# A change to a kernel

A Trainium2 kernel in Tile. Each change is traced through the code before it is run; then its result is given, and at the end why.

## The inputs

From the reference program:

~~~python
D_MODEL = 1024
BATCH = 1
SEQ = 1024
DEPTH = 1
GRID_W = 64
MEM_LEN = 256
ML_HEADS = 4
ML_WIDTH = D_MODEL // 2
ML_DIM = ML_WIDTH // ML_HEADS
ML_CHUNK = 128
NA_HEADS = 8
NA_WIDTH = D_MODEL - ML_WIDTH
NA_DIM = NA_WIDTH // NA_HEADS
NA_ROWS = 8
NA_COLS = 16
XA_HEADS = 4
XA_DIM = D_MODEL // XA_HEADS
D_FF = 128 * ((8 * D_MODEL // 3 + 127) // 128)
IN_COLS = 4 * ML_WIDTH + 4 * ML_HEADS + 3 * NA_WIDTH
DN_ALPHA = (2.0 * DEPTH) ** 0.25
DN_BETA = (8.0 * DEPTH) ** -0.25
LN_EPS = 1e-5
kernel_name = "hybrid_mlstm_natten_encoder"
_drawn_inputs = setup_inputs
def setup_inputs(seed: int = 0) -> dict:
    key = jax.random.key(seed)
    ks = jax.random.split(key, 28)
    L = DEPTH
    nrm = lambda k, shape: jax.random.normal(k, shape, jnp.float32)
    fb = jnp.linspace(3.0, 6.0, ML_HEADS, dtype=jnp.float32)
    f_fwd = 4 * ML_WIDTH + ML_HEADS
    f_bwd = 4 * ML_WIDTH + 3 * ML_HEADS
    b_in = 0.02 * nrm(ks[5], (L, IN_COLS))
    b_in = b_in.at[:, f_fwd:f_fwd + ML_HEADS].add(fb).at[:, f_bwd:f_bwd + ML_HEADS].add(fb)
    return {
        'x': nrm(ks[0], (BATCH, SEQ, D_MODEL)),
        'mem': nrm(ks[1], (BATCH, MEM_LEN, D_MODEL)),
        'ln_in_w': 1.0 + 0.02 * nrm(ks[2], (D_MODEL,)),
        'ln_in_b': 0.02 * nrm(ks[3], (D_MODEL,)),
        'w_in': nrm(ks[4], (L, D_MODEL, IN_COLS)) * D_MODEL ** -0.5,
        'b_in': b_in,
        'ml_norm_w': 1.0 + 0.02 * nrm(ks[6], (L, ML_WIDTH)),
        'na_rpb': 0.02 * nrm(ks[7], (L, NA_HEADS, 2 * NA_ROWS - 1, 2 * NA_COLS - 1)),
        'w_mix_out': nrm(ks[8], (L, D_MODEL, D_MODEL)) * (D_MODEL ** -0.5 * DN_BETA),
        'b_mix_out': 0.02 * nrm(ks[9], (L, D_MODEL)),
        'ln1_w': 1.0 + 0.02 * nrm(ks[10], (L, D_MODEL)),
        'ln1_b': 0.02 * nrm(ks[11], (L, D_MODEL)),
        'w_xq': nrm(ks[12], (L, D_MODEL, D_MODEL)) * D_MODEL ** -0.5,
        'w_xkv': nrm(ks[13], (L, D_MODEL, 2 * D_MODEL)) * D_MODEL ** -0.5,
        'w_xo': nrm(ks[14], (L, D_MODEL, D_MODEL)) * (D_MODEL ** -0.5 * DN_BETA),
        'b_xo': 0.02 * nrm(ks[15], (L, D_MODEL)),
        'ln2_w': 1.0 + 0.02 * nrm(ks[16], (L, D_MODEL)),
        'ln2_b': 0.02 * nrm(ks[17], (L, D_MODEL)),
        'w_up': nrm(ks[18], (L, D_MODEL, 2 * D_FF)) * D_MODEL ** -0.5,
        'b_up': 0.02 * nrm(ks[19], (L, 2 * D_FF)),
        'w_dw': nrm(ks[20], (L, 3, 2 * D_FF)) * 3.0 ** -0.5,
        'b_dw': 0.02 * nrm(ks[21], (L, 2 * D_FF)),
        'w_down': nrm(ks[22], (L, D_FF, D_MODEL)) * (D_FF ** -0.5 * DN_BETA),
        'b_down': 0.02 * nrm(ks[23], (L, D_MODEL)),
        'ln3_w': 1.0 + 0.02 * nrm(ks[24], (L, D_MODEL)),
        'ln3_b': 0.02 * nrm(ks[25], (L, D_MODEL)),
    }
def setup_inputs(seed=0):
    import zlib
    import numpy as np
    out = dict(_drawn_inputs(seed))
    spreads = {}
    factors = {'ml_norm_w': 21.518,
     'na_rpb': 171.859,
     'b_mix_out': 11.62,
     'ln1_w': 2.793,
     'ln1_b': 2.737,
     'b_xo': 3.286,
     'ln2_w': 2.724,
     'ln2_b': 2.698,
     'b_up': 6.462,
     'b_dw': 6.243,
     'b_down': 13.011,
     'ln3_w': 23.203,
     'ln3_b': 22.851}
    for name, (base, spread) in spreads.items():
        noise = np.random.default_rng([zlib.crc32(name.encode()), seed]).standard_normal(out[name].shape)
        drawn = base * np.exp(spread * noise) if base else spread * noise
        out[name] = jnp.asarray(drawn.astype(out[name].dtype))
    for name, factor in factors.items():
        out[name] = (out[name] * factor).astype(out[name].dtype)
    return out
~~~

## The kernel

This version passes the check below. Parts that the changes do not touch are left out, as marked.

~~~python
from contextlib import ExitStack, nullcontext
from functools import partial
import concourse.bass as bass
import concourse.tile as tile
from concourse import mybir
from concourse._compat import with_exitstack
F32 = mybir.dt.float32
F32R = mybir.dt.float32r
BF = mybir.dt.bfloat16
AF = mybir.ActivationFunctionType
OP = mybir.AluOpType
PSUM = bass.MemoryType.PSUM
D = 1024
SEQ = 1024
MEM = 256
NT = 8
FF = 2816
NFF = FF // 128
ALPHA = 2.0 ** 0.25
EPS = 1e-5
WP = 1088
BIG = 1e30
def mix(tc, anchor, main, total, fill, ftotal, lag, start=None):
    done = fdone = 0.0
    anchor[0] = start
    names = []
    more = True
    for cost in main:
        done += cost
        names.append(anchor[0])
        at = names[-1 - lag] if len(names) > lag else None
        while more and fdone / ftotal < done / total and at is not None:
            with tc.issue_after(at.ins):
                c = next(fill, None)
            if c is None:
                more = False
            else:
                fdone += c
    run(fill)
def run(gen):
    for _ in gen:
        pass
@with_exitstack
def encoder(ctx, tc, I, out, dbg=None):
    nc = tc.nc
    V, A, G, T, S = nc.vector, nc.scalar, nc.gpsimd, nc.tensor, nc.sync
    dbg = dbg or {}
    anchor = [None]
    def bcast_row(ap, n, off=0):
        return bass.AP(tensor=ap.tensor, offset=ap.offset + off, ap=[[0, 128], [1, n]])
    consts = ctx.enter_context(tc.tile_pool(name="consts", bufs=1, reuse_waits="tile"))
    vecs = ctx.enter_context(tc.tile_pool(name="vecs", bufs=1, reuse_waits="tile"))
    wp = ctx.enter_context(tc.tile_pool(name="weights", bufs=1, reuse_waits="tile"))
    xp = ctx.enter_context(tc.tile_pool(name="acts", bufs=1, reuse_waits="tile"))
    dram = ctx.enter_context(tc.tile_pool(name="scratch", bufs=1, space=bass.MemoryType.DRAM))
    pp = ctx.enter_context(tc.tile_pool(name="psum", bufs=1, space=PSUM))
    NB = {"X": 2, "Y": 3, "Z": 1, "tp": 2}
    SET = dict(tk="X", cl="X", xk="X", xv="X", st="X", stb="Y", rb="Y", s="Y", G="Z", num="Y", o="X", S="Y", xq="X", pv="X",
               fill="Z", fill2="ZX", out="XXYYYZ", z="XXYYYZ", dn=["tp"])
    turn = {}
    def bank(name):
        turn[name] = turn.get(name, -1) + 1
        tag = SET[name][turn[name] % len(SET[name])]
        return pp.tile([128, 512], F32, name=name, tag=tag, bufs=NB[tag])
    def tbank():
        return pp.tile([128, 512], F32, name="tp", tag="tp", bufs=2).rearrange("p (k t) -> p k t", k=4)
    def dscratch(name, shape):
        return dram.tile(shape, F32, name=name)
# ... lines 69 to 80 left out
    ident = consts.tile([128, 128], F32, name="ident")
    G.memset(ident, 0.0)
    G.affine_select(ident, ident, pattern=[[-1, 128]], compare_op=OP.not_equal, fill=1.0, base=0,
                    channel_multiplier=1)
    mhalf = consts.tile([128, 4], F32, name="mhalf")
    V.memset(mhalf, -0.5)
    bcol = consts.tile([128, 16], F32, name="bcol")
    S.dma_start(bcol, I["b_col"])
    def vec(i, name):
        t = vecs.tile([128, D], F32, name=f"vec{i}", tag=f"vec{i}")
        S.dma_start(t, bcast_row(I[name], D))
        return t
    def wload(src, a, b, eng=None, raw=None):
        n = a * b
        if raw is None:
            raw = wp.tile([128, WP], F32, name="wraw", tag="wraw", bufs=2)
        hi = wp.tile([128, WP], F32R, name="whi", tag="whi", bufs=5)
        lo = wp.tile([128, WP], F32R, name="wlo", tag="wlo", bufs=5)
        r3 = raw[:, :n]
        S.dma_start(r3, src)
        A.activation(hi[:, :n], r3, AF.Copy)
        (eng or G).tensor_tensor(lo[:, :n], r3, hi[:, :n].bitcast(F32), OP.subtract)
        return (hi[:, :n].rearrange("p (a b) -> p a b", a=a), lo[:, :n].rearrange("p (a b) -> p a b", a=a))
    class Stream:
        def __init__(self, items, ahead, eng=(None,)):
            self.items, self.ahead, self.eng, self.got, self.n = items, ahead, eng, {}, 0
        def get(self, i):
            while self.n < min(len(self.items), i + 1 + self.ahead):
                self.got[self.n] = wload(*self.items[self.n], self.eng[self.n % len(self.eng)])
                self.n += 1
            return self.got.pop(i)
    def slot(tag):
        return (xp.tile([128, 4096], F32R, name=tag + "h", tag=tag + "h"),
                xp.tile([128, 4096], F32R, name=tag + "l", tag=tag + "l"))
    def half_view(s):
        return tuple(t.rearrange("p (k t) -> p k t", k=8) for t in s)
    def mm3(ps, lh, ll, rh, rl, first, last):
        T.matmul(ps, lh, rh, start=first, stop=False)
        T.matmul(ps, lh, rl, start=False, stop=False)
        return T.matmul(ps, ll, rh, start=False, stop=last)
    def split(hi, lo, src, scale=None):
        if scale is None:
            A.activation(hi, src, AF.Copy)
            V.tensor_tensor(lo, src, hi.bitcast(F32), OP.subtract)
    def ln_tile(r, w_t, b_t, small, late=False, hold=None):
        st = small.tile([128, 2, 6], F32, name="lnst", bufs=3)
# ... lines 127 to 129 left out
        mv = small.tile([128, 2], F32, name="lnmv", bufs=3)
        V.bn_aggr(mv, st)
        rs = small.tile([128, 2], F32, name="lnrs", bufs=3)
# ... lines 133 to 143 left out
    def to_T(h, dst, tt):
        dh, dl = dst[tt // 4]
        o = (tt % 4) * 128
        for q in range(2):
            pt = tbank()
            for k in range(4):
                T.transpose(pt[:, k, :], h[:, (4 * q + k) * 128:(4 * q + k + 1) * 128], ident)
            split(dh[:, 4 * q:4 * q + 4, o:o + 128], dl[:, 4 * q:4 * q + 4, o:o + 128], pt)
    with ExitStack() as ca:
        yml = None
        with ExitStack() as cm:
            ml = cm.enter_context(tc.tile_pool(name="ml", bufs=1, reuse_waits="tile"))
            Vh = [ml.tile([128, 4, 4, 129], F32, name=f"V{i}") for i in range(2)]
            smallA = cm.enter_context(tc.tile_pool(name="smallA", bufs=1, reuse_waits="tile"))
            gates = ml.tile([128, NT, 16], F32, name="gates")
            for v_ in Vh:
                V.memset(v_[:, :, :, 128:129], 1.0)
            def Vc(c):
                return Vh[c // 4][:, c % 4]
            x1, x2 = slot("X1"), slot("X2")
            xT = [half_view(x1), half_view(x2)]
            def tok(k, tt):
                h, l = xT[tt // 4]
                o = (tt % 4) * 128
                return h[:, k, o:o + 128], l[:, k, o:o + 128]
            with ExitStack() as c1:
                w1 = c1.enter_context(tc.tile_pool(name="w1", bufs=1, reuse_waits="tile"))
                ones = smallA.tile([128, 128], F32, name="ones")
# ... lines 172 to 178 left out
                def tok_chunk(c, tt, w):
# ... lines 180 to 192 left out
                    else:
                        e = w1.tile([128, 256], F32, name="ev", tag="ev", bufs=3)
# ... lines 195 to 203 left out
                def load_x(tt):
                    xs[tt] = w1.tile([128, D], F32, name="x", tag="x", bufs=4)
                    S.dma_start(xs[tt], I["x"][tt * 128:(tt + 1) * 128, :])
# ... lines 207 to 210 left out
                btok = w1.tile([128, 1552], F32, name="btok")
                S.dma_start(btok, bcast_row(I["b_tok"], 1552))
                w1_ = [ws.get(2), ws.get(3)]
                mlw = w1.tile([128, 512], F32, name="mlw")
                for tt in range(NT):
                    if tt + 2 < NT:
                        load_x(tt + 2)
                    if tt == 4:
                        S.dma_start(mlw, bcast_row(I["ml_norm_w"], 512))
                    x = xs[tt]
                    ln_tile(x, lnw, lnb, smallA, late=tt < 3)
# ... lines 222 to 235 left out
            mw = cm.enter_context(tc.tile_pool(name="mw", bufs=1, reuse_waits="tile"))
            qk = [[mw.tile([128, 4, 512], F32, name=f"{n}{i}") for n in "qk"] for i in range(2)]
            def qc(c):
                o = (c % 4) * 128
                return qk[c // 4][0][:, :, o:o + 128]
            def kc(c):
                o = (c % 4) * 128
                return qk[c // 4][1][:, :, o:o + 128]
            triU = smallA.tile([128, 128], F32, name="triU", tag="triU")
            triL = smallA.tile([128, 128], F32, name="triL", tag="triL")
# ... lines 246 to 249 left out
            def s64(name):
                return smallA.tile([128, 64], F32, name=name)
            a_sb, g_sb, ekw, dec, dmin = (s64(n) for n in ("a_sb", "g_sb", "ekw", "dec", "dmin"))
            def gate_gen():
# ... lines 254 to 256 left out
                def dv(t, d):
                    return t[:, d * 32:(d + 1) * 32].rearrange("p (c h) -> p c h", c=8)
# ... lines 259 to 271 left out
                aend = smallA.tile([1, 64], F32, name="aend")
# ... lines 273 to 279 left out
                cx = [smallA.tile([64, 256], F32, name=f"cx{i}") for i in range(2)]
# ... lines 281 to 284 left out
                for s in (1, 2, 4, 8, 16, 32, 64):
                    a_, b_ = cx[cur], cx[1 - cur]
                    V.tensor_tensor(b_[0:32, 64:192], a_[0:32, 64:192], a_[0:32, 64 - s:192 - s], OP.max)
                    V.tensor_tensor(b_[32:64, 64:192], a_[32:64, 64:192], a_[32:64, 64 + s:192 + s], OP.max)
                    cur = 1 - cur
                cmx = cx[cur]
                gm = smallA.tile([64, 1], F32, name="gm")
# ... lines 292 to 296 left out
                rows = smallA.tile([1, 3, 64], F32, name="rows")
# ... lines 298 to 300 left out
                def jv(ap, j):
                    v = bass.AP(tensor=ap.tensor, offset=ap.offset + j * 4, ap=[ap.ap[0], [60 - 8 * j, 2], [1, 4]])
                    return v
# ... lines 304 to 312 left out
                mcol = smallA.tile([64, 1], F32, name="mcol")
                V.tensor_copy(mcol, pb[:64, 128:129])
                Mr = smallA.tile([128, 128], F32, name="Mr", tag="triU")[:64]
                V.tensor_scalar(Mr, cmx[:, 64:192], mcol, None, op0=OP.max)
                S.dma_start(mrow_d, Mr)
                ir = smallA.tile([128, 128], F32, name="ir", tag="triL")[:64]
# ... lines 319 to 331 left out
            def k_weighted(c, d):
                pt = tbank()
                for h in range(4):
                    T.transpose(pt[:, h, :], kc(c)[:, h, :], ident)
                kw = mw.tile([128, 4, 128], F32, name="kw", tag="kw", bufs=2)
                for h in range(4):
                    k = d * 32 + c * 4 + h
                    A.activation(kw[:, h, :], pt[:, h, :], AF.Copy, scale=ekw[:, k:k + 1])
                return kw
            def state(c, d, kw, prev, new, name):
                for hp in range(2):
                    ps = bank(name)[:, :258].rearrange("p (h e) -> p h e", h=2)
                    for i in range(2):
                        anchor[0] = T.matmul(ps[:, i, :], kw[:, 2 * hp + i, :], Vc(c)[:, 2 * hp + i, :], start=True,
                                             stop=True)
                    for i in range(2):
# ... lines 348 to 355 left out
            def Cb(c, h):
                b = 4 * c + h
                return cbt[b // 7][:, b % 7 * 129:b % 7 * 129 + 129]
            def back_gen():
                for i in range(3):
                    cbt.append(vecs.tile([128, D], F32, name=f"vec{i}", tag=f"vec{i}"))
                cbt.append(mw.tile([128, 903], F32, name="cb3"))
                for c in range(7, 0, -1):
                    kw = k_weighted(c, 1)
                    yield
                    state(c, 1, kw, partial(Cb, c) if c < 7 else None, partial(Cb, c - 1), "stb")
                    yield
            pre = {}
            def prep(c):
                cs = slice(c * 128, (c + 1) * 128)
                mo = mw.tile([128, 512], F32, name="mo", tag="mo", bufs=2)
                Ev, Qv = (wp.tile([128, WP], F32R, name=t_, tag=t_, bufs=5).bitcast(F32)[:, :1024].rearrange(
                    "p (d h t) -> p d h t", d=2, h=4) for t_ in ("whi", "wlo"))
                Es, Qs = [], []
                for d in range(2):
                    k0 = d * 32 + c * 4
                    E = Ev[:, d]
                    S.dma_start(E, bcast_row(mrow_d, 512, k0 * 128).rearrange("p (h t) -> p h t", h=4))
                    for h in range(4):
                        A.activation(E[:, h, :], E[:, h, :], AF.Exp, scale=-1.0,
# ... lines 381 to 386 left out
                    if (d == 0 and c > 0) or (d == 1 and c < 7):
                        q2 = Qv[:, d]
                        S.dma_start(q2, bcast_row(irow_d, 512, k0 * 128).rearrange("p (h t) -> p h t", h=4))
                        G.tensor_tensor(q2, q2, qc(c), OP.mult)
                    Qs.append(q2)
                S.dma_start(mo, mo_d[cs, :])
                pre[c] = mo, Es, Qs
            def gram(c):
                pg_ = bank("G").rearrange("p (h t) -> p h t", h=4)
                for h in range(4):
                    T.matmul(pg_[:, h, :], kc(c)[:, h, :], qc(c)[:, h, :], start=True, stop=True)
                for E in pre[c][1]:
                    V.tensor_tensor(E, E, pg_, OP.mult)
            colw = Stream([(I["w_col"][i], 8, 128) for i in range(16)], 2)
            bsc = smallA.tile([128, 16], F32, name="bsc")
            sml = 128.0 ** -0.5
            V.tensor_copy(bsc, bcol)
            V.tensor_scalar(bsc[:, 4:8], bcol[:, 4:8], sml, None, op0=OP.mult)
            V.tensor_scalar(bsc[:, 8:12], bcol[:, 8:12], -0.125, None, op0=OP.mult)
            gg = gate_gen()
            bg = back_gen()
            next(gg)
            wc = {}
            n = 0
            todo = [(i, hf) for i in range(14) for hf in range(2)] + [(14, 1), (15, 1), (14, 0), (15, 0)]
            for i, hf in todo:
                    if i not in wc:
                        wc[i] = colw.get(i)
                    wh, wl = wc[i]
                    next(gg, None)
                    if n >= 17:
                        next(bg, None)
                    if n == 30:
                        prep(0)
                        gram(0)
                    n += 1
                    ps = bank("cl")
                    for k in range(8):
                        mm3(ps, wh[:, k, :], wl[:, k, :], xT[hf][0][:, k, :], xT[hf][1][:, k, :], k == 0, k == 7)
                    b = bsc[:, i:i + 1]
                    ts = slice(hf * 512, hf * 512 + 512)
                    if i < 4:
                        V.tensor_scalar(qk[hf][0][:, i, :], ps, b, None, op0=OP.add)
                    elif i < 8:
                        V.tensor_scalar(qk[hf][1][:, i - 4, :], ps, sml, b, op0=OP.mult, op1=OP.add)
                    else:
                        e = mw.tile([128, 512], F32, name="ev2", tag="ev2", bufs=2)
                        if i < 12:
                            V.tensor_scalar(e, ps, -0.125, b, op0=OP.mult, op1=OP.add)
                        else:
                            V.tensor_scalar(e, ps, b, None, op0=OP.add)
                        S.dma_start(nqk_d[i - 8, :, ts], e)
            yml = tuple(t.rearrange("p (k t) -> p k t", k=4) for t in slot("X1"))
            x2b = slot("X2")
            oraw = [x2b[0].bitcast(F32)[:, i * D:(i + 1) * D] for i in range(4)]
            memT_h = x2b[1][:, 0:2048].rearrange("p (k t) -> p k t", k=8)
            memT_l = x2b[1][:, 2048:4096].rearrange("p (k t) -> p k t", k=8)
            def mem_gen():
                for q in range(2):
                    raw = wp.tile([128, WP], F32, name="wraw", tag="wraw", bufs=2)
                    S.dma_start(raw[:, :1024], I["memT"][:, q * 1024:(q + 1) * 1024])
                    A.activation(x2b[1][:, q * 1024:(q + 1) * 1024], raw[:, :1024], AF.Copy)
                    V.tensor_tensor(x2b[1][:, 2048 + q * 1024:2048 + (q + 1) * 1024], raw[:, :1024],
                                    x2b[1][:, q * 1024:(q + 1) * 1024].bitcast(F32), OP.subtract)
                items = [(I["w_xk"][i], 8, 128) for i in range(8)]
                items += [(I["w_xv"][c, kh], 4, 256) for c in range(4) for kh in range(2)]
                ws = Stream(items, 2, (V, None))
                yield 0
                for i in range(8):
                    wh, wl = ws.get(i)
                    ps = bank("xk")[:, :256]
                    for k in range(8):
                        mm3(ps, wh[:, k, :], wl[:, k, :], memT_h[:, k, :], memT_l[:, k, :], k == 0, k == 7)
                    e = mw.tile([128, 512], F32, name="ev2", tag="ev2", bufs=2)
                    A.activation(e[:, :256], ps, AF.Copy)
                    S.dma_start(xk_d[i], e[:, :256])
                    yield 1
                for c in range(4):
                    w = [ws.get(8 + 2 * c), ws.get(9 + 2 * c)]
                    for mt in range(2):
                        ps = bank("xv")[:, :256]
                        for k in range(8):
                            wh, wl = w[k // 4]
                            mm3(ps, memT_h[:, k, mt * 128:(mt + 1) * 128], memT_l[:, k, mt * 128:(mt + 1) * 128],
                                wh[:, k % 4, :], wl[:, k % 4, :], k == 0, k == 7)
                        e = mw.tile([128, 512], F32, name="ev2", tag="ev2", bufs=2)
                        A.activation(e[:, :256], ps, AF.Copy)
                        S.dma_start(xv_d[mt * 128:(mt + 1) * 128, c * 256:(c + 1) * 256], e[:, :256])
                        yield 1
            def ml_gen():
                Cf = None
                kw = k_weighted(0, 0)
                for c in range(NT):
                    cs = slice(c * 128, (c + 1) * 128)
                    mo, Es, Qs = pre.pop(c)
                    if c < 7:
                        prep(c + 1)
                    yield 0
                    hm = mw.tile([128, 4, 128], F32, name="hm", tag="hm", bufs=2)
                    for d in range(2):
                        k0 = d * 32 + c * 4
                        Cs = Cf if d == 0 else partial(Cb, c)
                        for hp in range(2):
                            ps = bank("num")[:, :258].rearrange("p (h e) -> p h e", h=2)
                            for i in range(2):
                                h = 2 * hp + i
                                T.matmul(ps[:, i, :], Es[d][:, h, :], Vc(c)[:, h, :], start=True, stop=Qs[d] is None)
                                if Qs[d] is not None:
                                    anchor[0] = T.matmul(ps[:, i, :], Qs[d][:, h, :], Cs(h), start=False,
                                                         stop=True)
                            dn = mw.tile([128, 2], F32, name="dn", bufs=4)
                            V.scalar_tensor_tensor(dn, ps[:, :, 128], -1.0, dmin[:, k0 + 2 * hp:k0 + 2 * hp + 2],
                                                   op0=OP.mult, op1=OP.max)
                            V.tensor_tensor(dn, ps[:, :, 128], dn, OP.max)
                            V.reciprocal(dn, dn)
                            for i in range(2):
                                h = 2 * hp + i
                                if d == 0:
                                    A.activation(hm[:, h, :], ps[:, i, :128], AF.Copy, scale=dn[:, i:i + 1])
                                else:
                                    V.scalar_tensor_tensor(hm[:, h, :], ps[:, i, :128], dn[:, i:i + 1], hm[:, h, :],
                                                           op0=OP.mult, op1=OP.add)
                        yield 1.8
                    if c < 7:
                        Ct = mw.tile([128, 4, 129], F32, name="Cf", tag="Cf", bufs=2)
                        Cn = partial(lambda t_, h: t_[:, h, :], Ct)
                        state(c, 0, kw, Cf, Cn, "st")
                        Cf = Cn
                        gram(c + 1)
                        kw = k_weighted(c + 1, 0) if c < 6 else None
                    yield 2.3
                    st = mw.tile([128, 4, 6], F32, name="hst", bufs=2)
                    mv = mw.tile([128, 4, 2], F32, name="hmv", bufs=2)
                    for h in range(4):
                        V.bn_stats(st[:, h, :], hm[:, h, :])
                    for h in range(4):
                        V.bn_aggr(mv[:, h, :], st[:, h, :])
                    rs = mw.tile([128, 4], F32, name="hrs", bufs=2)
                    V.tensor_scalar(rs, mv[:, :, 1], EPS, None, op0=OP.add)
                    G.tensor_tensor(rs, rs, mhalf, OP.pow)
                    nb = mw.tile([128, 4], F32, name="hnb", bufs=2)
                    V.scalar_tensor_tensor(nb, mv[:, :, 0], -1.0, rs, op0=OP.mult, op1=OP.mult)
                    for h in range(4):
                        A.activation(hm[:, h, :], hm[:, h, :], AF.Identity, scale=rs[:, h:h + 1], bias=nb[:, h:h + 1])
                    V.tensor_tensor(hm, hm, mo.rearrange("p (h t) -> p h t", h=4), OP.mult)
                    pt = tbank()
                    for h in range(4):
                        T.transpose(pt[:, h, :], hm[:, h, :], ident)
                    split(yml[0][:, :, cs], yml[1][:, :, cs], pt)
                    yield 0.5
            mg = mem_gen()
            next(mg)
            mix(tc, anchor, ml_gen(), 48.3, mg, 14.5, 0)
        def out_w(wname, k0, engs=(None,) * 4, raws=(None,) * 4):
            return [wload(I[wname][(k0 + k) * 128:(k0 + k + 1) * 128, :], 1, 1024, engs[k], raws[k])
                    for k in range(4)]
        def out_half(w, y, res, dst, work, name, after=None, bias=None, rbufs=3, early=False):
            rs = {}
            def load_r(tt):
                if tt == 0 and early:
                    rs[tt] = wp.tile([128, WP], F32, name="wraw", tag="wraw", bufs=2)[:, :D]
                else:
                    rs[tt] = work.tile([128, D], F32, name="r", tag="r", bufs=rbufs)
                S.dma_start(rs[tt], res[tt * 128:(tt + 1) * 128, :])
            load_r(0)
            yield 0
            for tt in range(NT):
                if tt + 1 < NT:
                    load_r(tt + 1)
                r = rs.pop(tt)
                for ch in range(2):
                    ps = bank(name)
                    for k in range(4):
                        yh, yl = y(k, tt)
                        wh, wl = w[k]
                        cc = slice(ch * 512, ch * 512 + 512)
                        mm3(ps, yh, yl, wh[:, 0, cc], wl[:, 0, cc], k == 0, k == 3)
                    rc = r[:, ch * 512:ch * 512 + 512]
                    if bias is not None:
                        V.scalar_tensor_tensor(rc, rc, ALPHA, ps, op0=OP.mult, op1=OP.add)
                    else:
                        V.tensor_tensor(rc, ps, rc, OP.add)
                    yield 1
                if bias is not None:
                    G.tensor_tensor(r, r, bias, OP.add)
                if dst is not None:
                    S.dma_start(dst[tt * 128:(tt + 1) * 128, :], r)
                if after is not None:
                    yield from after(tt, r)
        wA = out_w("w_mix_out", 0, (V, None, V, None), oraw)
        yna = tuple(t.rearrange("p (k t) -> p k t", k=4) for t in slot("X2"))
        with ExitStack() as cn:
            nw = cn.enter_context(tc.tile_pool(name="nw", bufs=1, reuse_waits="tile"))
            masks = vecs.tile([128, D], F32, name="vec0", tag="vec0").bitcast(BF)[:, :1920]
            G.dma_start(masks, I["na_mask"])
            mo_ = {}
            o = 0
            for ct in range(3):
                for R in (8, 12):
                    mo_[ct, R] = masks[:, o:o + R * 32].rearrange("p (r c) -> p r c", c=32)
                    o += R * 32
            tabs = {}
            def tab_tiles(ct):
                for rt, R in ((0, 8), (1, 12), (3, 8)):
                    tabs[ct, rt] = nw.tile([128, R, 32], F32, name=f"tb{ct}_{rt}")
            def q_tiles(i):
                return tuple(nw.tile([128, 4, 128], F32R, name=f"qs{n}{i}") for n in "hl")
            tab_tiles(0)
            qs = [q_tiles(0)]
            tab_tiles(1)
            wide1 = nw.tile([128, 12, 48], F32, name="wide")
            tab_tiles(2)
            qs += [q_tiles(1), q_tiles(2)]
            for n_, w_, b_ in (("qr", 1024, 2), ("kr", 1024, 2), ("kh", 512, 2), ("kl", 512, 2), ("r", 1024, 2)):
                nw.tile([128, w_], F32, name=n_, tag=n_, bufs=b_)
            for a_, b_ in qs:
                V.memset(a_.bitcast(F32), 0.0)
                V.memset(b_.bitcast(F32), 0.0)
            CB = [0, 8, 24, 32]
            def na_gen():
                n = 0
                for p in range(4):
                    if p % 2:
                        wide = wide1
                    else:
                        wide = vecs.tile([128, D], F32, name="vec1", tag="vec1")[:, :576].rearrange(
                            "p (r c) -> p r c", r=12)
                    S.dma_start(wide, I["na_wide"][p])
                    if p == 0:
                        qr = vecs.tile([128, D], F32, name="vec2", tag="vec2").rearrange("p (r c) -> p r c", c=64)
                        kr = wp.tile([128, WP], F32, name="wraw", tag="wraw", bufs=2)[:, :D].rearrange(
                            "p (r c) -> p r c", c=64)
                    else:
                        qr = nw.tile([128, 16, 64], F32, name="qr", tag="qr", bufs=2)
                        kr = nw.tile([128, 16, 64], F32, name="kr", tag="kr", bufs=2)
                    S.dma_start(qr, nqk_d[p].rearrange("p (r c) -> p r c", c=64))
                    S.dma_start(kr, nqk_d[4 + p].rearrange("p (r c) -> p r c", c=64))
                    for cb in range(4):
                        ct = (0, 1, 1, 2)[cb]
                        k0 = CB[cb]
                        if cb != 2:
                            for rt, R, dk0 in ((0, 8, 4), (1, 12, 0), (3, 8, 0)):
                                tb = tabs[ct, rt]
                                x0 = (16, 8, 0)[ct]
                                G.tensor_tensor(tb, mo_[ct, R], wide[:, dk0:dk0 + R, x0:x0 + 32], OP.subtract)
                        qh, ql = qs[n % 3]
                        n += 1
                        for h in range(2):
                            hs = slice(h * 64, h * 64 + 64)
                            src = qr[hs, :, cb * 16:cb * 16 + 16].rearrange("p (g r) c -> p g r c", r=4)
                            oh = qh[hs, :, h * 64:h * 64 + 64].rearrange("p g (r c) -> p g r c", c=16)
                            ol = ql[hs, :, h * 64:h * 64 + 64].rearrange("p g (r c) -> p g r c", c=16)
                            A.activation(oh, src, AF.Copy)
                            (V if n < 3 else G).tensor_tensor(ol, src, oh.bitcast(F32), OP.subtract)
                        kh = nw.tile([128, 16, 32], F32R, name="kh", tag="kh", bufs=2)
                        kl = nw.tile([128, 16, 32], F32R, name="kl", tag="kl", bufs=2)
                        A.activation(kh, kr[:, :, k0:k0 + 32], AF.Copy)
                        (V if n < 3 else G).tensor_tensor(kl, kr[:, :, k0:k0 + 32], kh.bitcast(F32), OP.subtract)
                        vt = nw.tile([128, 4, 128], F32, name="vt", tag="vt", bufs=3)
                        for g in range(4):
                            S.dma_start(vt[:, g, :],
                                        bass.AP(tensor=nv_d.tensor, offset=nv_d.offset + (g * 256 + k0) * 512 + p * 128,
                                                ap=[[64 * 512, 4], [512, 32], [1, 128]]))
                        po = bank("o").rearrange("p (g t) -> p g t", g=4)
                        for g in range(4):
                            r0, R, rt = ((0, 8, 0), (0, 12, 1), (4, 12, 1), (8, 8, 3))[g]
                            nk = R * 32
                            ps = bank("S")[:, :nk]
                            mm3(ps, qh[:, g, :], ql[:, g, :], kh[:, r0:r0 + R, :].rearrange("p r c -> p (r c)"),
                                kl[:, r0:r0 + R, :].rearrange("p r c -> p (r c)"), True, True)
                            P = nw.tile([128, 384], F32, name="P", tag="P", bufs=5)
                            mn = nw.tile([128, 2], F32, name="mn", bufs=6)
                            V.tensor_tensor_reduce(P[:, :nk], ps, tabs[ct, rt].rearrange("p r c -> p (r c)"), 1.0, BIG,
                                                   OP.add, OP.min, mn[:, 0:1])
                            A.activation(P[:, :nk], P[:, :nk], AF.Exp, scale=-1.0, bias=mn[:, 0:1],
                                         accum_out=mn[:, 1:2])
                            V.reciprocal(mn[:, 1:2], mn[:, 1:2])
                            V.tensor_scalar(P[:, :nk], P[:, :nk], mn[:, 1:2], None, op0=OP.mult)
                            yield 1
                            nb = R // 4
                            pt = tbank()
                            for b in range(nb):
                                T.transpose(pt[:, b, :], P[:, b * 128:(b + 1) * 128], ident)
                            PT = nw.tile([128, 3, 128], F32, name="PT", tag="PT", bufs=3)
                            A.activation(PT[:, :nb, :], pt[:, :nb, :], AF.Copy)
                            for b in range(nb):
                                anchor[0] = T.matmul(po[:, g, :], vt[:, r0 // 4 + b, :], PT[:, b, :], start=b == 0,
                                                     stop=b == nb - 1)
                            yield 1
                        for h in range(2):
                            hs = slice(h * 64, h * 64 + 64)
                            src = po[hs, :, h * 64:h * 64 + 64].rearrange("p g (r c) -> p g r c", c=16)
                            oh = yna[0][hs, p, :].rearrange("p (g r c) -> p g r c", r=4, c=64)[:, :, :, cb * 16:cb * 16 + 16]
                            ol = yna[1][hs, p, :].rearrange("p (g r c) -> p g r c", r=4, c=64)[:, :, :, cb * 16:cb * 16 + 16]
                            split(oh, ol, src)
            def ylk(y):
                return lambda k, tt: (y[0][:, k, tt * 128:(tt + 1) * 128], y[1][:, k, tt * 128:(tt + 1) * 128])
            wB = []
            bmo = nw.tile([128, D], F32, name="bmo")
            def out_a():
                yield from out_half(wA, ylk(yml), h0_d, part0_d, nw,
                                    "fill", bias=bmo, rbufs=2, early=True)
                wB.extend(out_w("w_mix_out", 4, (V, None, V, None)))
            oa = out_a()
            for _ in range(3):
                next(oa)
            S.dma_start(bmo, bcast_row(I["b_mix_out"], D))
            mix(tc, anchor, na_gen(), 128.0, oa, 14.0, 0)
    if "yml" in dbg:
        S.dma_start(dbg["yml"], yml[0].bitcast(F32))
        S.dma_start(dbg["yna"], yna[0].bitcast(F32))
        S.dma_start(dbg["ymll"], yml[1].bitcast(F32))
        S.dma_start(dbg["ynal"], yna[1].bitcast(F32))
    with ExitStack() as cb_:
        yp = cb_.enter_context(tc.tile_pool(name="yp", bufs=1, reuse_waits="tile"))
        small = cb_.enter_context(tc.tile_pool(name="smallB", bufs=1, reuse_waits="tile"))
        LAG = 3
        def slotY():
            return (yp.tile([128, 4096], F32R, name="Yh", tag="Yh"), yp.tile([128, 4096], F32R, name="Yl", tag="Yl"))
        with ExitStack() as cB:
            wk = cB.enter_context(tc.tile_pool(name="wkB", bufs=1, reuse_waits="tile"))
            h1 = [half_view(slot("X1")), half_view(slotY())]
            lw, lb = vec(0, "ln1_w"), vec(1, "ln1_b")
            rq = []
            holds = []
            def after1(tt, r):
                holds.append(ln_tile(r, lw, lb, small, hold=holds[-1] if holds else None))
                S.dma_start(h1_d[tt * 128:(tt + 1) * 128, :], r)
                rq.append((tt, r))
                if len(rq) > LAG:
                    t_, r_ = rq.pop(0)
                    to_T(r_, h1, t_)
                yield 1
            run(out_half(wB, ylk(yna), part0_d, None, wk, "out", after1, rbufs=7))
            if "h1" in dbg:
                for i in range(2):
                    S.dma_start(dbg["h1"][i], h1[i][0].bitcast(F32))
                    S.dma_start(dbg["h1l"][i], h1[i][1].bitcast(F32))
            qsl = [half_view(slot("X2")), None]
            xqw = Stream([(I["w_xq"][i % 8], 8, 128) for i in range(16)], 2)
            def xq_gen():
                for n in range(16):
                    hf, i = n // 8, n % 8
                    if n == 8:
                        qsl[1] = half_view(slot("X1"))
                    wh, wl = xqw.get(n)
                    ps = bank("xq" if n < XQ0 else "fill2")
                    for k in range(8):
                        a = mm3(ps, wh[:, k, :], wl[:, k, :], h1[hf][0][:, k, :], h1[hf][1][:, k, :], k == 0, k == 7)
                    if n < XQ0:
                        anchor[0] = a
                    qh, ql = qsl[hf][0][:, i, :], qsl[hf][1][:, i, :]
                    A.activation(qh, ps, AF.Copy, scale=-1.0 / 16.0)
                    V.scalar_tensor_tensor(ql, ps, -1.0 / 16.0, qh.bitcast(F32), op0=OP.mult, op1=OP.subtract)
                    yield 1
            XQ0 = 4
            xg = xq_gen()
            for i in range(XQ0):
                if i > 0:
                    t_, r_ = rq.pop(0)
                    to_T(r_, h1, t_)
                next(xg)
        with ExitStack() as cC:
            wk = cC.enter_context(tc.tile_pool(name="wkC", bufs=1, reuse_waits="tile"))
            kvs = {}
            def load_kv(h):
                raw = wk.tile([128, 1024], F32, name="kvr", tag="kvr")
                kr, vr = (raw[:, i * 512:i * 512 + 512].rearrange("p (a m) -> p a m", a=2) for i in range(2))
                t = [wk.tile([128, 2, 256], F32R, name=n, tag=n, bufs=2) for n in ("kh", "kl", "vh", "vl")]
                S.dma_start(kr, xk_d[2 * h:2 * h + 2].rearrange("a p m -> p a m"))
                S.dma_start(vr, xv_d[:, h * 256:(h + 1) * 256].rearrange("(a p) m -> p a m", p=128))
                for s, a, b in ((kr, t[0], t[1]), (vr, t[2], t[3])):
                    A.activation(a, s, AF.Copy)
                    G.tensor_tensor(b, s, a.bitcast(F32), OP.subtract)
                kvs[h] = t
            def attn(order):
                for h, hf in order:
                    kh, kl, vh, vl = kvs[h]
                    qh, ql = qsl[hf]
                    PTh = wk.tile([128, 2, 512], F32R, name="PTh", tag="PTh", bufs=2)
                    PTl = wk.tile([128, 2, 512], F32R, name="PTl", tag="PTl", bufs=2)
                    for tt in range(4):
                        t0 = slice(tt * 128, tt * 128 + 128)
                        ps = bank("S")[:, :256]
                        for kk in range(2):
                            mm3(ps, qh[:, 2 * h + kk, t0], ql[:, 2 * h + kk, t0], kh[:, kk, :], kl[:, kk, :],
                                kk == 0, kk == 1)
                        mn = small.tile([128, 2], F32, name="mn", bufs=6)
                        V.tensor_reduce(mn[:, 0:1], ps, axis=mybir.AxisListType.X, op=OP.min)
                        P = wk.tile([128, 256], F32, name="P", tag="P", bufs=3)
                        A.activation(P, ps, AF.Exp, scale=-1.0, bias=mn[:, 0:1], accum_out=mn[:, 1:2])
                        V.reciprocal(mn[:, 1:2], mn[:, 1:2])
                        V.tensor_scalar(P, P, mn[:, 1:2], None, op0=OP.mult)
                        pt = tbank()
                        for b in range(2):
                            T.transpose(pt[:, b, :], P[:, b * 128:(b + 1) * 128], ident)
                        split(PTh[:, :, t0], PTl[:, :, t0], pt[:, 0:2, :])
                        yield 1
                    for dd in range(2):
                        ps = bank("pv")
                        for b in range(2):
                            ds_ = slice(dd * 128, dd * 128 + 128)
                            anchor[0] = mm3(ps, vh[:, b, ds_], vl[:, b, ds_], PTh[:, b, :], PTl[:, b, :], b == 0, b == 1)
                        split(qh[:, 2 * h + dd, :], ql[:, 2 * h + dd, :], ps)
                        yield 1
                    if hf == 1 and h < 2:
                        load_kv(h + 2)
            def okT(k0):
                def f(k, tt):
                    o = (tt % 4) * 128
                    return tuple(t[:, k0 + k, o:o + 128] for t in qsl[tt // 4])
                return f
            load_kv(0)
            load_kv(1)
            mix(tc, anchor, attn([(0, 0), (1, 0)]), 12.0, xg, 14.0, 0, anchor[0])
            wD = []
            def out_c():
                yield from out_half(out_w("w_xo", 0, (V, None, V, None)), okT(0), h1_d, part1_d, wk, "fill2",
                                    bias=vec(2, "b_xo"), rbufs=2)
                wD.extend(out_w("w_xo", 4, (V, None, V, None)))
            mix(tc, anchor, attn([(0, 1), (1, 1), (2, 0), (3, 0), (2, 1), (3, 1)]), 36.0, out_c(), 15.0, 0)
        def ztile():
            return [bank("z"), bank("z")]
        groups = [[2 * i, 2 * i + 1] for i in range(9)] + [[18, 19, 20, 21]]
        items, where = [], {}
        def want(key, it):
            where[key] = len(items)
            items.append(it)
        seq = [("up", 0), ("up", 1)]
        for gi in range(9):
            seq += [("up", 2 * gi + 2), ("up", 2 * gi + 3), ("down", gi)]
        seq += [("up", 20), ("up", 21), ("down", 9)]
        for kind, v in seq:
            if kind == "up":
                want(("g", v), (I["w_up"][v], 8, 128))
                want(("u", v), (I["w_up"][NFF + v], 8, 128))
            else:
                for f in groups[v]:
                    want(("d", f), (I["w_down"][f * 128:(f + 1) * 128, :], 1, 1024))
        ws = Stream(items, 1)
        def zmm(w, z, hf):
            wh, wl = w
            for k in range(8):
                mm3(z[hf], wh[:, k, :], wl[:, k, :], h2[hf][0][:, k, :],
                    h2[hf][1][:, k, :], k == 0, k == 7)
        with ExitStack() as cD:
            wk = cD.enter_context(tc.tile_pool(name="wkD", bufs=1, reuse_waits="tile"))
            h2 = [half_view(slotY()), None]
# ... lines 835 to 837 left out
            def after2(tt, r):
                if tt == 4:
                    h2[1] = half_view(slot("X2"))
                holds.append(ln_tile(r, lw, lb, small, hold=holds[-1] if holds else None, late=tt == NT - 1))
                S.dma_start(h2_d[tt * 128:(tt + 1) * 128, :], r)
                rq.append((tt, r))
                if len(rq) > LAG:
                    t_, r_ = rq.pop(0)
                    to_T(r_, h2, t_)
                yield 1
# ... lines 848 to 863 left out
        with ExitStack() as cE:
            wk = cE.enter_context(tc.tile_pool(name="wkE", bufs=1, reuse_waits="tile"))
            yr = tuple(t.rearrange("p (f t) -> p f t", f=4) for t in slot("X1"))
            acc = wk.tile([128, NT, D], F32, name="acc")
            for tt in range(NT):
                S.dma_start(acc[:, tt, :], h2_d[tt * 128:(tt + 1) * 128, :])
            bup = wk.tile([128, 2 * NFF], F32, name="bup")
            wdw = wk.tile([128, 3, 2 * NFF], F32, name="wdw")
            bef = wk.tile([128, 2 * NFF], F32, name="bef")
# ... lines 873 to 875 left out
            e0 = wk.tile([128, 2, 2 * NFF], F32, name="e0")
# ... lines 877 to 897 left out
            for kind, v in seq:
                if kind == "up":
# ... lines 900 to 908 left out
                    cg = wk.tile([128, SEQ], F32, name="cg", tag="cg", bufs=2)
                    if v % 2:
                        cu = vecs.tile([128, SEQ], F32, name="vec1", tag="vec1")
                    else:
                        cu = wk.tile([128, SEQ], F32, name="cu", tag="cu")
# ... lines 914 to 925 left out
                    def part(ps, i, tt, ch):
                        t0 = slice(tt * 128, tt * 128 + 128)
                        c0 = slice(ch * 512, ch * 512 + 512)
                        wh, wl = wd[i]
                        f = fs[i] % 4
                        mm3(ps, yr[0][:, f, t0], yr[1][:, f, t0], wh[:, 0, c0], wl[:, 0, c0], i == 0, i == len(fs) - 1)
                    def add(ps, tt, ch):
                        c0 = slice(ch * 512, ch * 512 + 512)
                        if v == 0:
                            V.scalar_tensor_tensor(acc[:, tt, c0], acc[:, tt, c0], ALPHA, ps, op0=OP.mult, op1=OP.add)
                        else:
                            V.tensor_tensor(acc[:, tt, c0], ps, acc[:, tt, c0], OP.add)
# ... lines 938 to 959 left out
_OUT = ((1, SEQ, D), "float32")
def layout(inputs):
    import numpy as np
    f = lambda n: np.asarray(inputs[n], dtype=np.float32)
    C = np.ascontiguousarray
# ... lines 965 to 967 left out
    for n in ("ln_in_w", "ln_in_b"):
        a[n] = C(f(n))
    for n in ("ml_norm_w", "b_mix_out", "ln1_w", "ln1_b", "b_xo", "ln2_w", "ln2_b", "b_down", "ln3_w", "ln3_b"):
        a[n] = C(f(n)[0])
    for n in ("w_mix_out", "w_xo", "w_down"):
        a[n] = C(f(n)[0])
    w, b = f("w_in")[0], f("b_in")[0]
    def kpieces(m):
        return m.reshape(2, 4, 128, m.shape[1]).transpose(0, 2, 1, 3)
    def cols(m):
        return C(m.reshape(8, 128, m.shape[1] // 128, 128).transpose(2, 1, 0, 3))
# ... lines 979 to 1015 left out
def kernel(**inputs):
    import concourse.bacc as bacc
    from concourse.bass_utils import run_bass_kernel_spmd
    arrays = layout(inputs)
    nc = bacc.Bacc("TRN2", target_bir_lowering=False, num_devices=1)
    aps = {n: nc.dram_tensor(f"in_{n}_dram", a.shape, F32, kind="ExternalInput").ap() for n, a in arrays.items()}
    out = nc.dram_tensor("out_0_dram", (SEQ, D), F32, kind="ExternalOutput").ap()
    with tile.TileContext(nc, schedule_with_timeline_sim=True) as tc:
        encoder(tc, aps, out)
    r = run_bass_kernel_spmd(nc, [{f"in_{n}_dram": a for n, a in arrays.items()}], core_ids=[0])
    return r.results[0]["out_0_dram"].reshape(_OUT[0])
~~~

## The check

Each version is built for the chip and then run in the instruction-level simulator with its race detector on. The run must end, and the outputs must be finite and agree with the reference within bounds. A version can fail by a data race, a semaphore race, a deadlock, NaN or inf, wrong values, a read of memory that it has not written, or a refusal by the build. The simulator fills memory that was never written with NaN and refuses most reads of bytes that still belong to an earlier tile. Tile gives a tile its slot at its first write; tiles of one tag take their slots in the order in which the code first writes them, while other ready work may be reordered; a deadlock over slots is found when the kernel is built.

## Change 1, to the kernel above

~~~diff
--- before.py
+++ after.py
@@ -536,7 +536,7 @@
                     yield 0.5
             mg = mem_gen()
             next(mg)
-            mix(tc, anchor, ml_gen(), 48.3, mg, 14.5, 0)
+            mix(tc, anchor, ml_gen(), 48.3, mg, 14.5, 3)
         def out_w(wname, k0, engs=(None,) * 4, raws=(None,) * 4):
             return [wload(I[wname][(k0 + k) * 128:(k0 + k + 1) * 128, :], 1, 1024, engs[k], raws[k])
                     for k in range(4)]
@@ -573,7 +573,7 @@
                     S.dma_start(dst[tt * 128:(tt + 1) * 128, :], r)
                 if after is not None:
                     yield from after(tt, r)
-        wA = out_w("w_mix_out", 0, (V, None, V, None), oraw)
+        wA = out_w("w_mix_out", 0, (None, V, None, V), oraw)
         yna = tuple(t.rearrange("p (k t) -> p k t", k=4) for t in slot("X2"))
         with ExitStack() as cn:
             nw = cn.enter_context(tc.tile_pool(name="nw", bufs=1, reuse_waits="tile"))
@@ -599,9 +599,9 @@
             qs += [q_tiles(1), q_tiles(2)]
             for n_, w_, b_ in (("qr", 1024, 2), ("kr", 1024, 2), ("kh", 512, 2), ("kl", 512, 2), ("r", 1024, 2)):
                 nw.tile([128, w_], F32, name=n_, tag=n_, bufs=b_)
-            for a_, b_ in qs:
-                V.memset(a_.bitcast(F32), 0.0)
-                V.memset(b_.bitcast(F32), 0.0)
+            for (a_, b_), e_ in zip(qs, (V, G, G)):
+                e_.memset(a_.bitcast(F32), 0.0)
+                e_.memset(b_.bitcast(F32), 0.0)
             CB = [0, 8, 24, 32]
             def na_gen():
                 n = 0
@@ -688,10 +688,10 @@
                                     "fill", bias=bmo, rbufs=2, early=True)
                 wB.extend(out_w("w_mix_out", 4, (V, None, V, None)))
             oa = out_a()
-            for _ in range(3):
+            S.dma_start(bmo, bcast_row(I["b_mix_out"], D))
+            for _ in range(5):
                 next(oa)
-            S.dma_start(bmo, bcast_row(I["b_mix_out"], D))
-            mix(tc, anchor, na_gen(), 128.0, oa, 14.0, 0)
+            mix(tc, anchor, na_gen(), 128.0, oa, 15.0, 1)
     if "yml" in dbg:
         S.dma_start(dbg["yml"], yml[0].bitcast(F32))
         S.dma_start(dbg["yna"], yna[0].bitcast(F32))
~~~

### Trace

1. The hunks in order.
 - Hunk 1: the `mix` over `ml_gen` gets lag 3 instead of 0. This moves where `mem_gen` pieces are traced. It touches tags `whi`/`wlo` (5 slots), `wraw` (2), `ev2` (2) and bank tag X (2).
 - Hunk 2: the `lo` subtraction of `wA` swaps engines, to G, V, G, V. It touches `wlo`, the `oraw` views over X2h, and `whi`.
 - Hunk 3: the memsets of `qs[1]` and `qs[2]` go from V to G. These are `nw` tiles of shape [128,4,128] in SBUF.
 - Hunk 4: the `bmo` DMA moves ahead of the `next(oa)` calls. Five steps run instead of three, `ftotal` is 15 and the lag is 1. It touches `r`, `wraw`, bank Z, `part0_d` and the place where `wB` loads.

2. Lag 3, indexing. `at = names[-1 - lag] if len(names) > lag else None` needs four names and then takes index -4, which is in range. `ml_gen` yields 0, 1.8, 1.8, 2.3, 0.5 per chunk. `anchor[0] = start` makes it None at first. In chunk 0, `Qs[0]` is None because of `c > 0`, so the first anchor comes in d=1, and `names[2]` is the first non-None entry. With lag 0, filling began at the third yield (done 3.6, target 1.08, two pieces). With lag 3 it begins at the sixth yield, the zero-cost yield of c=1 (done 6.4, target 1.92, again two pieces). Every later yield has an anchor, so the catch-up points after that agree with the old ones. The edge only points to an older matmul.

3. Does the new first fill point deadlock on `whi`/`wlo`? It stands just after `prep(2)` in chunk 1, so the `Ev` tiles of chunks 1 and 2 are both live. `ws.get(0)` loads pieces 0, 1 and 2, which makes 2 + 3 = 5 of 5 slots. `ws.get(1)` asks for piece 3, and piece 0 is released by the `xk` matmuls of i=0, which stand earlier in the code and need only piece 0 and `memT`. The `lo` side counts the same. No cycle here.

4. A middle trip, the `xv` part: `w = [ws.get(8 + 2 * c), ws.get(9 + 2 * c)]` holds pieces 8+2c to 11+2c, four tiles, and two preps can be live beside them, so six are wanted for five slots. Who releases one? The `Es[d]` of chunk c is last read by the `num` matmuls of chunk c, whose operands are `Es`, `Qs`, `Vc` and the states. None comes from `prep(c + 1)` or from a stream piece traced later. Pieces 8+2c and 9+2c are last read by the `xv` matmuls, which need neither the newest piece nor a later prep. Each waiting request therefore has an owner that can finish, and `issue_after` puts edges from fill matmuls to main matmuls only, never the reverse.

5. Bank X: `st` and `xk`/`xv` share two slots, first written in code order. A `state` bank is released by the reading of its result in left-out lines of `state`; `xk`/`xv` are released by `A.activation(e[:, :256], ps, AF.Copy)`, with `ev2` freed by the following store. None of these needs a later X bank. The last trip: `ml_gen` costs 51.2 in all against 48.3, so the fill target ends near 15.4 of 16 pieces, and `run(fill)` takes anything left. All of `xk_d` and `xv_d` is written before `load_kv`.

6. Engine swap in `wA`. The line is `(eng or G).tensor_tensor(lo, r3, hi.bitcast(F32), OP.subtract)`. Both engines run this form in the old order too, and all operands are SBUF, so the Trainium skill's rule that GpSimd has no PSUM access is not touched. The next writer of those bytes is `yna` through the X2 tag, a new tile whose first write waits for the release by whichever engine read `oraw`. Values are equal: an fp32 subtraction either way.

7. G memsets. Is `e_.memset(a_.bitcast(F32), 0.0)` legal on G? `G.memset(ident, 0.0)` has the same form over F32 in SBUF. Three pairs zip with (V, G, G), so all six tiles are zeroed. The readers are the matmuls of `qh[:, g, :]`; `oh` and `ol` overwrite the diagonal halves from A and from V or G. Write-after-write across engines on a tracked tile receives a semaphore. The skill warns that consecutive Pool instructions are no barrier between Q7 cores, but each core owns its own 16 partitions, and a memset followed by a G subtraction `ol` (n ≥ 3) stays in the same partitions. The off-diagonal zeros are still written before the first matmul.

8. First bytes of `nw`: the G memsets and the early `bmo` DMA land on memory that `ml`, `mw` or `smallA` may have held. Their readers are all traced earlier, at the latest by the end of the first `mix`, and releases cover every accessor. Their completion needs nothing from `nw`. The pool's tags, their `bufs` and their sizes stay the same, so space does not change.

9. Five steps of `out_a`, by hand. `next` 1: `load_r(0)` into `wraw`. `next` 2: `load_r(1)` into `r` slot 0, then ch0 of tt=0. `next` 3: ch1. `next` 4: `G.tensor_tensor(r, r, bias, OP.add)` reads `bmo`, stores tile 0, `load_r(2)` into `r` slot 1, ch0 of tt=1. `next` 5: ch1 of tt=1.
 Would the fourth step have read an unwritten `bmo`? With the old DMA position after the loop it would; the changed code issues `S.dma_start(bmo, ...)` before the loop. That closes it.

10. Resources of those five steps. Bank Z has one buffer, which each `scalar_tensor_tensor` releases into `rc`; the grams that used Z before are finished with the ml part. `yml` tiles 0 and 1 and `wA` were traced before. `load_r(3)` comes in the sixth step, after the bias add and store of tile 1, so slot 0 gets a release from earlier code.

11. The rate with 15. Four of the 16 unit costs are gone, so 12 remain. `na_gen` yields 4·4·4·2 = 128. The first fill is at the third yield (0.35 > 0), with `names[1]` holding the first anchor. The twelfth piece is issued before done = 102.4, and at done = 103, since 12/15 < 103/128, `next(fill, None)` runs the tail with `wB.extend(out_w(...))` in p=3. Before the change this tail came in `run(fill)`.

12. Is the earlier `wB` safe? It needs two `wraw` slots: that of r tile 0, freed by its store, and that of `kr` of p=0, whose last readers are in p=0. Do both precede in code? Yes, p=3 begins at done 96. It needs four `whi`/`wlo` pairs: one slot is free and three come from `wA`, whose final matmuls (tt=7) were traced before the tail. No later consumer of these tags stands in `na_gen` (p>0 uses `nw` tiles), so holding `wB` blocks nothing. `None` returns from the generator, `more` becomes False, and the final `run(fill)` is empty. `wB` has four entries for the next `out_half`.

13. Weighing: no fault was met. Semaphores are all generated, and each moved instruction has its producers earlier in the code. The riskiest new access is the bias add of tile 0 in the fourth `next(oa)`, closed by `S.dma_start(bmo, bcast_row(I["b_mix_out"], D))` now standing before the loop. Second is the six-over-five pressure on `whi`, closed by the `num` matmuls releasing the older prep. The remaining doubt is in left-out lines of `prep` and `state` and in slot scheduling. The forecast is that the version passes.

Verdict before the run: it passes the check (chance of passing: 90 in 100).

### Result

The version passed the check.

## Why change 1 passed

A near version read memory that it had not written, or went out of bounds:

~~~text
RuntimeError: Attempt to read data for sbuf tensor bmo_4523 (id: 426) accessed memory that's potentially conflicting with
  - cb3_2392 (line 362, id: 181)
  - ev2_2977 (line 433, id: 220)
  - ev2_3005 (line 433, id: 221)
  - ev2_4436 (line 472, id: 394)
~~~

From that version to this one:

~~~diff
--- before.py
+++ after.py
@@ -689,7 +689,7 @@
                 wB.extend(out_w("w_mix_out", 4, (V, None, V, None)))
             oa = out_a()
+            S.dma_start(bmo, bcast_row(I["b_mix_out"], D))
             for _ in range(5):
                 next(oa)
-            S.dma_start(bmo, bcast_row(I["b_mix_out"], D))
             mix(tc, anchor, na_gen(), 128.0, oa, 15.0, 1)
     if "yml" in dbg:
~~~

The place where it could most easily break is the bias add in `out_half`. The generator's first `next(oa)` only loads tile 0, the second and third do its two halves, and the fourth runs `G.tensor_tensor(r, r, bias, OP.add)` with `bias=bmo` before it reaches its own yield. With three steps, as in the earlier kernel, that add came after the loop, so a `bmo` load after the loop was early enough. With five steps the add falls inside the loop. The line that keeps it right is `S.dma_start(bmo, bcast_row(I["b_mix_out"], D))`, which now stands before `for _ in range(5):`.

The near version differs only in leaving that line after the loop. There the add is traced before any write of `bmo`, so Tile has no write to order it after. The message names a read of `bmo_4523` whose bytes conflict with `cb3_2392` and three `ev2` tiles: `mw` tiles of the closed ml part, whose memory the `nw` pool took over. The rule comes from the check and the message: a tile must be written, in code order, before its first read, or the read meets an earlier tile's bytes or memory that was never written.

The trace in hindsight. The forecast was right. Step 9 decided it: it counted to the fourth `next(oa)` and saw that the old DMA position would leave `bmo` unwritten, exactly the near version's failure. Step 2 says "Every later yield has an anchor, so the catch-up points after that agree with the old ones"; recounted, the first fills are at done 3.6 and 6.4, two pieces each, so it holds. Step 11's twelve remaining costs and 128 yields also hold. One step is false in its reason: step 7 says that, since each core owns its own 16 partitions, "a memset followed by a G subtraction `ol` (n ≥ 3) stays in the same partitions". The Q7 cores of a Pool instruction are counted from the operand's start partition, so in the subtraction for h = 1, which starts at partition 64, core 0 writes partitions of `ql` that core 4 cleared in the memset of all 128. For `qs[2]`, whose first subtraction runs on G, program order alone therefore does not order the two writes; a semaphore wait must, and the printed code does not show whether Tile places one. The pass shows only that the check found no fault there. Steps 3 to 5 rested partly on left-out lines of `prep` and `state`; the pass settles their doubt about a slot deadlock, the six-over-five pressure on `whi`/`wlo` included. Nothing was run on a chip.

To carry over. When a generator is advanced by more steps before a load, count which `next` first runs the reader of the loaded tile, and check that the load stands before that step in the code.
